# A change to a kernel

A Trainium2 kernel in raw Bass. Each change is traced through the code before it is run; then its result is given, and at the end why.

## The inputs

From the reference program:

~~~python
D_MODEL = 1024
BATCH = 1
SEQ = 256
DEPTH = 1
CHUNK = 64
Q_BLOCK = 128
SSM_WIDTH = D_MODEL // 2
SSM_GROUP = 16
SSM_GROUPS = SSM_WIDTH // SSM_GROUP
SSM_STATE = 64
ATT_HEADS = 4
ATT_SUB_DIM = 64
ATT_V_DIM = 2 * ATT_SUB_DIM
ATT_QK_WIDTH = ATT_HEADS * 2 * ATT_SUB_DIM
ATT_V_WIDTH = ATT_HEADS * ATT_V_DIM
IN_WIDTH = SSM_WIDTH + 2 * ATT_QK_WIDTH + ATT_V_WIDTH + 2 * D_MODEL
N_EXPERTS = 32
TOP_K = 4
D_EXPERT = D_MODEL
SWIGLU_ALPHA = 1.702
SWIGLU_LIMIT = 7.0
MOE_BLOCK = 256
RMS_EPS = 1e-6
kernel_name = "hybrid_s5_diffattn_moe_block"
~~~

The reference program's inputs, by name, type and shape:

~~~text
x: float32 [1, 256, 1024]
norm1_g: float32 [1, 1024]
w_in: float32 [1, 1024, 4096]
b_gate: float32 [1, 2048]
ssm_a_re: float32 [1, 32, 64]
ssm_a_im: float32 [1, 32, 64]
ssm_log_dt: float32 [1, 32]
ssm_b_re: float32 [1, 32, 64, 16]
ssm_b_im: float32 [1, 32, 64, 16]
ssm_c_re: float32 [1, 32, 16, 64]
ssm_c_im: float32 [1, 32, 16, 64]
ssm_d: float32 [1, 512]
ssm_w_glu: float32 [1, 512, 512]
ssm_b_glu: float32 [1, 512]
q_norm_g: float32 [1, 64]
k_norm_g: float32 [1, 64]
lambda_q1: float32 [1, 64]
lambda_k1: float32 [1, 64]
lambda_q2: float32 [1, 64]
lambda_k2: float32 [1, 64]
subln_g: float32 [1, 128]
w_proj_ssm: float32 [1, 512, 1024]
w_proj_att: float32 [1, 512, 1024]
w_out: float32 [1, 1024, 1024]
norm2_g: float32 [1, 1024]
w_router: float32 [1, 1024, 32]
b_router: float32 [1, 32]
w_up: float32 [1, 32, 1024, 2048]
b_up: float32 [1, 32, 2048]
w_down: float32 [1, 32, 1024, 1024]
b_down: float32 [1, 32, 1024]
~~~

## The kernel

This version passes the check below. Parts that the changes do not touch are left out, as marked.

~~~python
import math
from contextlib import ExitStack
import concourse.bass as bass
from concourse import mybir
ALU = mybir.AluOpType
ACT = mybir.ActivationFunctionType
F32 = mybir.dt.float32
I32 = mybir.dt.int32
U32 = mybir.dt.uint32
AX = mybir.AxisListType.X
P = 128
D = 1024
TOK = 256
TT = TOK // P
KT = D // P
G, PS, H = 32, 64, 16
GG = G // 2
S = G * H
L = P // H
NC = TOK // L
# ... lines 21 to 23 left out
CHUNK = 64
E, TOPK = 32, 4
SLOTS = 64
EXTRA = TOK * TOPK // (SLOTS + 1)
# ... lines 28 to 37 left out
LC = 3 * E
RING = 3
SEMS = """diag scale_ps ident a_in c_in b_in vec_in d_in lam_in dve_step pool_step x_sq x_var x_rs xn xT_ps xT dt aT_in
 aT_ps cT_ps trig sincos win_t cp_ready u_sb dram_out u_back q_sq v_sb qk_var qk_rs qk_tm wT_ps wT_sb
 kk_ps kk_sb kk_d m_zero m_in cp_zero U_ps U_sb st_ps st_sb sT_ps s_prev y_ps y_sb yT_ps gelu_sq
 gelu_w gelu_s yT glu_ps glu_s yg gate_sb qkT_ps qkT kz_fill score smax prob lam_e lam_n wt w_ps
# ... lines 44 to 50 stand in the diff
        KB = 256
        arena = ctx.enter_context(nc.sbuf_tensor("arena", [P, 207 * KB], F32))
        u_dram = nc.dram_tensor("u_scratch", (TOK, S), F32, kind="Internal").ap()
        table_dram = nc.dram_tensor("table_scratch", (P, 3), I32, kind="Internal").ap()
        def at(kb, *dims):
            n = 1
            for d in dims:
                n *= d
            o = int(kb * KB)
            v = arena[:, o:o + n]
            names = "abcd"[:len(dims)]
            if len(dims) > 1:
                v = v.rearrange(f"p ({' '.join(names)}) -> p {' '.join(names)}",
                                **{k: d for k, d in zip(names, dims)})
            return v
        UT, DT = KT // 2, KT // 4
        SHARED = UT - 2
        ORDER = (SHARED, *range(SHARED), SHARED + 1)
        ORDER_0 = tuple(range(UT))
        up_w = [[at(16 * j, 2, 2, D) for j in range(UT)] for _ in range(2)]
        up_w[1][SHARED:] = [at(kb, 2, 2, D) for kb in (104, 160)]
# ... lines 72 to 86 left out
        wg = at(68, 4, 4, P)
        u_tm = at(92, TT, S)
        S_sb = at(92, 4, 2, P)
        hx = at(96, TT, D)
# ... lines 91 to 93 left out
        oT = at(104, HEADS, TOK)
        o2 = at(108, HEADS, TOK)
        xnT = at(112, KT, TOK)
        xT = at(84, KT, TOK)
        diag = at(194, TT, P)
        x_scale = at(195, TOK)
        stream = [at(120 + 8 * i, 8, PIECE) for i in range(RING)]
        last_piece = at(112, 8, PIECE)
        gates = at(144, 16, TOK)
# ... lines 103 to 106 left out
        yg = at(160, 4, TOK)
        ge1, ge2 = at(160, L, 4, NC), at(164, L, 4, NC)
        o_rs = at(164, HEADS, TOK)
# ... lines 110 to 116 stand in the diff
        wTs = at(194, 2, 2, P)
        cTr, cTi = at(188, GG, H), at(189, GG, H)
        Pr, Pi = at(190, GG, 9), at(190.75, GG, 9)
# ... lines 120 to 125 left out
        yT = at(196, 4, TOK)
        ident = at(200, P)
        ones = at(200.5, P)
        ltri = at(201, P)
        iota = at(201.5, 5 * SLOTS)
        tq = at(202.75, TOK)
        tk = at(203.75, TOK)
        e0 = at(204.75, SLOTS)
# ... lines 134 to 145 left out
        g1 = sm(0, KT)
# ... lines 147 to 165 left out
        warm = sm(288, 1)
        hv = sm(454, TT)
        hrs = sm(456, TT)
        g2 = sm(458, KT)
        g2_rows = sm(466, KT)
# ... lines 171 to 175 left out
        hT = at(176, KT, TOK)
        bup = at(156, 2, 512)
        bdn = [at(142, 512), at(144, 512)]
        xg = at(192, KT, SLOTS)
        glu_t = at(136, 4 * P)
        lin_t = at(138, 4 * P)
        act_s = lin_t
        sig_t = at(140, 4 * P)
        actT = at(142, 4, 2, SLOTS)
# ... lines 185 to 193 stand in the diff
        gw_k = at(148, TT, E, TOPK)
        lg = at(152, TT, E)
        top_v = at(152.25, TT, 8)
# ... lines 197 to 199 left out
        rank = at(153.5, TT, E)
        cnt = at(153.75, E)
        ovf = at(153.875, E)
        ovt = at(154, E)
        cum = at(154.125, E)
# ... lines 205 to 211 stand in the diff
        table_i = at(152.75, 4).bitcast(I32)
        B = [ctx.enter_context(nc.psum_tensor(f"bank{i}", [P, 512], F32)) for i in range(8)]
        s = {n: ctx.enter_context(nc.semaphore(n)) for n in SEMS}
# ... lines 215 to 217 left out
        up_in = [[ctx.enter_context(nc.semaphore(f"up{i}_in")) for i in range(UT)]] * 2
        up_in[1] = up_in[0][:SHARED] + [ctx.enter_context(nc.semaphore(f"up{i}_in_odd")) for i in range(SHARED, UT)]
        dn_in = [[ctx.enter_context(nc.semaphore(f"dn{i}_in_{parity}")) for i in range(DT)]
                 for parity in ("even", "odd")]
        piece_used = ctx.enter_context(nc.semaphore("piece_used"))
        bup_in = [ctx.enter_context(nc.semaphore(f"bup_in_{parity}")) for parity in ("even", "odd")]
# ... lines 224 to 254 left out
        w_up, w_dn, b_up = a["w_up"][0], a["w_down"][0], a["b_up"][0]
# ... lines 256 to 260 left out
        def _(sp):
            def load_up_tile(b, e, parity, j):
                sp.dma_start(up_w[parity][j],
                             w_up[bass.ds(e, 1), 2 * P * j:2 * P * (j + 1), :]
                             .rearrange("o (p r) (h n) -> p (o r) h n", r=2, h=2)).then_inc(up_in[parity][j], 16)
            def load_dn(b, e, parity, j):
                sp.dma_start(dn_w[parity][j],
                             w_dn[bass.ds(e, 1), 4 * P * j:4 * P * (j + 1), :]
                             .rearrange("o (p r) n -> p (o r) n", p=P)).then_inc(dn_in[parity][j], 16)
            for t in range(TT):
                sp.dma_start(hx[:, t, :], a["x"][0, P * t:P * t + P, :]).then_inc(x_in[t], 16)
            sp.dma_start(g1, a["norm1_g"][0].rearrange("(k p) -> p k", p=P),
                         allow_slow_non_contiguous=True).then_inc(s["g1_in"], 16)
            for src, o in ((a["ssm_a_re"], 0), (a["ssm_a_im"], 1)):
                sp.dma_start(natA[0:GG, o, :], src[0].rearrange("(g t) p -> g (t p)", t=2))\
                  .then_inc(s["a_in"], 16)
            sp.dma_start(dts[0:GG], a["ssm_log_dt"][0].rearrange("(g t) -> g t", t=2))\
# ... lines 278 to 280 left out
            for i in (*range(21), PIECES - 1, *range(21, PIECES - 1)):
                if i == 12:
                    sp.wait_ge(s["m_zero"], 1)
                    sp.wait_ge(s["kk_d"], 1)
                    for t in range(L):
                        for q in range(4):
                            sp.dma_start(MM[H * t:H * t + H, 8 * q:8 * q + 8, H * t:P],
                                         KK[32 * q:32 * q + H].rearrange("p i t n -> p (i t) n")[:, :, 0:P - H * t])\
                                .then_inc(s["m_in"], 16)
                if i == PIECES - 1:
                    sp.wait_ge(piece_used, 16)
                elif i >= RING:
                    sp.wait_ge(piece_used, i - RING + 1)
                arrived = last_in if i == PIECES - 1 else slot_in[i % RING]
                for dst, src in piece(i):
                    sp.dma_start(dst, src).then_inc(arrived, 16)
                if i == 0:
                    for n, half in enumerate((a["ssm_c_re"], a["ssm_c_im"])):
                        for dup in range(2):
                            sp.dma_start(c_sb[:, n, :, dup, :],
                                         half[0].rearrange("g h p -> (g h) p").rearrange("(i q) p -> q i p", q=P))\
                              .then_inc(s["c_in"], 16)
                if i == 3:
                    for n, name in enumerate(("lambda_q1", "lambda_k1", "lambda_q2", "lambda_k2")):
                        sp.dma_start(lamrow[:, n, :], a[name][0:1, :].to_broadcast([P, SUB]))\
                          .then_inc(s["lam_in"], 16)
                if i == 4:
                    skip = a["ssm_d"][0:1, :].rearrange("o (i q n) -> o q i n", i=4, q=4)
                    for q in range(4):
                        sp.dma_start(dB[32 * q:32 * q + 32].rearrange("p i t h -> p i (t h)"),
                                     skip[:, q].to_broadcast([32, 4, 2 * H])).then_inc(s["d_in"], 16)
                if i == 5:
                    sp.dma_start(bgate, a["b_gate"][0].rearrange("(n p) -> p n", p=P),
                                 allow_slow_non_contiguous=True).then_inc(s["vec_in"], 16)
                    sp.dma_start(subg, a["subln_g"][0].rearrange("(p o) -> p o", o=1)).then_inc(s["vec_in"], 16)
                if i == 6:
                    for t in range(4):
                        sp.dma_start(bglu[32 * t:32 * t + 32],
                                     a["ssm_b_glu"][0][P * t:P * t + P].rearrange("(q r) -> r q", q=4),
                                     allow_slow_non_contiguous=True).then_inc(s["vec_in"], 16)
                if i == 7:
                    for t in range(2):
                        for dst, name in ((qg, "q_norm_g"), (kg, "k_norm_g")):
                            sp.dma_start(dst[64 * t:64 * t + 64], a[name][0].rearrange("(p o) -> p o", o=1))\
                              .then_inc(s["vec_in"], 16)
                if i == 16:
                    sp.wait_ge(s["y_ps"], 1)
                    sp.wait_ge(s["yT_ps"], 2)
                for k in ups_after.get(i, ()):
                    load_up_tile(0, 0, 0, k)
                for j in downs_after.get(i, ()):
                    load_dn(0, 0, 0, j)
            def load_bias(e, parity):
                v = b_up[bass.ds(e, 1), :].rearrange("o (h n c) -> o n h c", h=2, n=2)
# ... lines 335 to 347 stand in the diff
                sp.wait_ge(s["bup_used"], b)
                load_bias(following, 1 - parity)
            def load_up(b, e, parity, order=ORDER):
                for k in range(SHARED):
                    sp.wait_ge(s["up_used"], UT * b - UT + order.index(k) + 1)
                    load_up_tile(b, e, parity, k)
            def load_ahead(b, e, parity):
                sp.wait_ge(s["up_used"], UT * b - UT)
                for k in range(SHARED, UT):
                    load_up_tile(b, e, parity, k)
            def load_downs(b, e, parity):
                for j in range(DT):
                    sp.wait_ge(s["dn_used"], DT * b - 2 * DT + j + 1)
                    load_dn(b, e, parity, j)
# ... lines 362 to 368 stand in the diff
            load_downs(2, 2, 0)
            sp.wait_ge(s["table_in"], 16)
            fourth_last = sp.value_load(table_row[0:1, 2:3], min_val=E - 4, max_val=E + EXTRA - 3)
            last_b = fourth_last + 3
            with sp.Fori(2, TURN, 2) as b:
                this, after, later = expert_of(b), expert_of(b + 1), expert_of(b + 2)
                after_up = expert_of(b + 1)
                load_next_bias(b, after, 0)
                load_up(b, this, 0)
# ... lines 378 to 380 left out
                load_up(b + 1, after_up, 1)
# ... lines 382 to 384 left out
            load_up(TURN, expert_of(TURN), 0)
            load_ahead(TURN + 1, expert_of(TURN + 1), 1)
            with sp.Fori(TURN + 1, last_b, 2) as b:
                this, after, later = expert_of(b), expert_of(b + 1), expert_of(b + 2)
                after_up = expert_of(b + 1)
                load_next_bias(b, after, 1)
                load_up(b, this, 1)
                load_downs(b, this, 1)
                load_ahead(b + 1, after, 0)
                load_next_bias(b + 1, later, 0)
                load_up(b + 1, after_up, 0)
# ... lines 396 to 398 left out
            load_up(last_b, last, 1)
            load_downs(last_b, last, 1)
            for t in range(TT):
                for n in range(2):
                    sp.wait_ge(s["fin"], 2 * t + n + 1)
                    sp.dma_start(out[0, P * t:P * t + P, 512 * n:512 * n + 512],
                                 hx[:, t, 512 * n:512 * n + 512]).then_inc(s["fin_out"], 16)
            sp.wait_ge(s["fin_out"], 64)
        @block.gpsimd
        def _(pool):
            steps = [0]
            def link(ins):
                steps[0] += 1
                ins.then_inc(s["pool_step"], 1)
                pool.wait_ge(s["pool_step"], steps[0])
            pool.memset(warm, 0.0).then_inc(s["warm"], 1)
            pool.wait_ge(s["warm"], 1)
            pool.memset(ones, 1.0)
            link(pool.memset(ident, 0.0))
            pool.affine_select(out=ident, in_=ident, compare_op=ALU.not_equal, fill=1.0, base=0,
                               pattern=[[-1, P]], channel_multiplier=1).then_inc(s["ident"], 1)
            pool.memset(ltri, 1.0)
# ... lines 421 to 423 left out
            link(pool.affine_select(out=ltri, in_=ltri, compare_op=ALU.is_gt, fill=0.0, base=0,
                                    pattern=[[1, P]], channel_multiplier=-1))
            for half in range(2):
                lo = 64 * half
                for row in range(2):
                    q0, k0 = P * row, P * row + CHUNK
                    pool.affine_select(out=tq[lo:lo + 64, q0:q0 + CHUNK], in_=tq[lo:lo + 64, q0:q0 + CHUNK],
                                       compare_op=ALU.not_equal, fill=1.0, base=-row,
                                       pattern=[[0, CHUNK]], channel_multiplier=1)
                    last = pool.affine_select(out=tk[lo:lo + 64, k0:k0 + CHUNK],
                                              in_=tk[lo:lo + 64, k0:k0 + CHUNK],
                                              compare_op=ALU.not_equal, fill=-BIG, base=-row,
                                              pattern=[[0, CHUNK]], channel_multiplier=1)
                link(last)
# ... lines 438 to 444 stand in the diff
            pool.memset(CR[0:64, :, 1, :], 0.0)
            link(pool.memset(CI[0:64, :, 1, :], 0.0))
            pool.memset(CR[64:P, :, 0, :], 0.0)
# ... lines 448 to 451 left out
            for t in range(TT):
                for half in range(2):
                    o = (slice(None), slice(4 * half, 4 * half + 4), slice(P * t, P * t + P))
                    pool.tensor_tensor(xnT[o], xT[o],
                                       x_scale[:, P * t:P * t + P].unsqueeze(1).to_broadcast([P, 4, P]), ALU.mult)\
# ... lines 457 to 468 left out
            for t, lo in ((0, 64), (1, 0)):
                pool.tensor_copy(qz[lo:lo + 64, t], tq[lo:lo + 64].unsqueeze(1).to_broadcast([64, HEADS, TOK]))
                pool.tensor_copy(kz[lo:lo + 64, t], tk[lo:lo + 64].unsqueeze(1).to_broadcast([64, HEADS, TOK]))\
# ... lines 472 to 480 stand in the diff
            pool.dma_start(g2, a["norm2_g"][0].rearrange("(k p) -> p k", p=P),
                           allow_slow_non_contiguous=True).then_inc(s["wr_in"], 16)
            pool.dma_start(g2_rows.rearrange("p (j r) -> p j r", r=2),
                           a["norm2_g"][0].rearrange("(j p r) -> p j r", p=P, r=2),
                           allow_slow_non_contiguous=True).then_inc(s["wr_in"], 16)
            pool.wait_ge(s["out_ps"], 4)
# ... lines 487 to 491 left out
            pool.memset(iota[:, 4 * SLOTS:], 4.0 * TOK).then_inc(s["loop_z"], 1)
# ... lines 493 to 498 left out
        def _(pe):
# ... lines 500 to 509 left out
            for t in range(TT):
                pe.wait_ge(x_in[t], 16)
                for half in range(2):
                    transposes([(B[2 * t + half][:, P * k:P * k + P],
                                 hx[:, t, P * (4 * half + k):P * (4 * half + k) + P]) for k in range(4)])\
# ... lines 515 to 530 left out
            pe.matmul(B[7][:, 0:TOK], ones, diag.rearrange("p t n -> p (t n)"), start=True, stop=True)\
# ... lines 532 to 539 left out
            for i in range(2, 8):
                if i == 4:
                    pe.wait_ge(s["cT"], 1)
                for t in range(TT):
                    z_piece(i, xnT, 2 * (i // 2) + t, t)
            def gate_tile(n):
# ... lines 546 to 551 left out
                for k in range(KT):
                    last = pe.matmul(B[n % 2][:, 0:TOK], slot_of(i)[:, k, P * (n % 2):P * (n % 2) + P],
                                     xnT[:, k, :], start=(k == 0), stop=(k == KT - 1))
                last.then_inc(s["gate_ps"] if n % 2 == 0 else piece_used, 1)
# ... lines 556 to 572 left out
            for half in range(2):
                pe.wait_ge(s["wT_sb"], 5 + half)
# ... lines 575 to 608 left out
            def chunk_outputs():
                pe.wait_ge(s["m_in"], 16 * L * 4)
                for slot in range(4):
                    def o(q):
                        return B[6 + slot // 2][32 * q:32 * q + 32, 256 * (slot % 2):256 * (slot % 2) + 256]
                    for n, (prev, cc) in enumerate(((Spr, CR), (Spi, CI))):
                        for q in range(4):
                            i = 4 * slot + q
                            pe.matmul(o(q), prev[:, i, :], cc[:, i, :, H:H + P], start=(n == 0), stop=False,
                                      skip_group_check=True, tile_position=(0, 32 * q))
# ... lines 619 to 650 left out
            def values(u):
# ... lines 652 to 655 left out
                for j in range(t + 1):
                    last = pe.matmul(B[4 + h // 2][:, TOK * (h % 2) + P * t:TOK * (h % 2) + P * t + P],
# ... lines 658 to 660 left out
            def glu():
                pe.wait_ge(s["wg"], 1)
                pe.wait_ge(s["yT"], 2)
                for q2 in range(4):
                    for q in range(4):
                        last = pe.matmul(B[q2 // 2][:, TOK * (q2 % 2):TOK * (q2 % 2) + TOK],
                                         wg[:, q, q2, :],
# ... lines 668 to 687 left out
            for m in range(2):
                pe.wait_ge(s["o_sq"], m + 1)
                pe.matmul(B[2 + m][:, :], ones, o2[:, 2 * m:2 * m + 2, :],
# ... lines 691 to 693 left out
            for n in range(KT):
# ... lines 695 to 698 left out
                if n == 4:
                    pe.wait_ge(s["o_read"], 2)
                for q in range(4):
                    if n == 0 and q % 2 == 0:
                        pe.wait_ge(s["yg"], q // 2 + 1)
                    last = pe.matmul(B[n // 2][:, TOK * (n % 2):TOK * (n % 2) + TOK],
# ... lines 705 to 711 left out
            for n in range(KT):
                if n % 4 == 0:
                    piece_arrived(19 + n // 4)
                for q in range(4):
                    last = pe.matmul(B[4 + n // 2][:, TOK * (n % 2):TOK * (n % 2) + TOK],
# ... lines 717 to 722 left out
            pe.wait_ge(s["mixed"], 4)
            def up_bias(b, parity):
                pe.wait_ge(bup_in[parity], 16 * b + (16 if parity else 32))
                for h in range(2):
                    for n in range(2):
                        r = 64 * n + 32 * parity
                        last = pe.matmul(B[n][64 * h:64 * h + 64, :], e0[r:r + 1, :], bup[r:r + 1, h, :],
                                         start=True, stop=False, skip_group_check=True)
                last.then_inc(s["bup_used"], 1)
            def turn_h(t, half):
                pe.wait_ge(s["h"], 2 * t + half + 1)
                if t == 1:
                    pe.wait_ge(s["hT"], half + 1)
                transposes([(B[4 + half][:, P * k:P * k + P],
                             hx[:, t, P * (4 * half + k):P * (4 * half + k) + P]) for k in range(4)])\
                    .then_inc(s["hT_ps"], 1)
            def logits(t, half):
                pe.wait_ge(s["wr_g"], 1)
                pe.wait_ge(s["hT"], 2 * t + half + 1)
                for k in range(4 * half, 4 * half + 4):
                    last = pe.matmul(B[6 + t][:, 0:LC], hT[:, k, P * t:P * t + P], wr[:, k, :],
# ... lines 744 to 749 stand in the diff
                    c = i - 21
                    for k in range(4):
                        last = pe.matmul(B[2 * t + c // 2][:, :], mixT[:, 4 * (c % 2) + k, P * t:P * t + P],
                                         halves(i)[:, k, :], start=(c % 2 == 0 and k == 0),
                                         stop=(c % 2 == 1 and k == 3))
                    if c % 2 == 1:
                        last.then_inc(s["out_ps"], 1)
                    if t == 1 and c == 0:
                        turn_h(0, 0)
                        turn_h(0, 1)
                    elif t == 1 and c == 1:
                        logits(0, 0)
# ... lines 762 to 778 stand in the diff
                                         hx[:, t, 512 * n:512 * n + 512], start=(t == 0), stop=(t == TT - 1),
# ... lines 780 to 786 stand in the diff
                for t in range(TT):
                    for n in range(2):
                        r = slice(64 * n, 64 * n + 64)
                        product = pe.matmul(B[4 + 2 * t + n][:, :], swT[r, t, :], y_s[r, :], start=False,
                                            stop=last, skip_group_check=True)
                        if last:
                            product.then_inc(s["summed"], 1)
            def turn_weights():
                pe.wait_ge(s["gw"], 1)
                transposes([(B[3][0:E, P * t:P * t + P], gw[:, t, :]) for t in range(TT)]).then_inc(s["gT_ps"], 1)
            def weighted_biases():
                pe.wait_ge(s["gT"], 1)
                pe.wait_ge(s["bd_in"], 32)
                for t in range(TT):
                    for n in range(2):
                        last = pe.matmul(B[4 + 2 * t + n][:, :], gwT[:, P * t:P * t + P],
                                         bdn[n], start=True, stop=False,
                                         skip_group_check=True)
# ... lines 805 to 816 stand in the diff
                        for n in range(2):
                            for h in range(2):
                                last = pe.matmul(B[n][64 * h:64 * h + 64, :], xg[:, 2 * j + r, :],
# ... lines 820 to 826 stand in the diff
                    pe.wait_ge(s["ysb"], b)
                    scatter()
                pe.wait_ge(s["dsel"], b + 1)
                transposes([(B[3][:, P * t:P * t + P], selw[:, t, :]) for t in range(TT)])\
                    .then_inc(s["swt_ps"], 1)
                if not last_block:
                    gather(b + 2)
# ... lines 834 to 837 left out
                if not last_block:
                    pe.wait_ge(s["glu_sb"], b + 1)
                    up_bias(b + 1, 1 - parity)
                    turn_rows(b + 2)
                pe.wait_ge(s["aT2"], b + 1)
                for k in range(KT):
                    if k % 4 == 0:
                        pe.wait_ge(dn_in[parity][k // 4], 8 * b + (8 if parity else 16))
                    for n in range(2):
                        last = pe.matmul(B[3][64 * n:64 * n + 64, :], actT[:, k % 4, k // 4, :],
                                         dn_w[parity][k // 4][:, k % 4, 512 * n:512 * n + 512],
# ... lines 849 to 857 stand in the diff
            last_b = fourth_last + 3
            with pe.Fori(1, last_b, 2) as b:
                expert_block(b, 1)
# ... lines 861 to 865 left out
        def _(act):
            act.wait_ge(s["warm"], 1)
            act.activation(warm, warm, ACT.Sqrt)
            for t in range(TT):
                act.wait_ge(x_in[t], 16)
                act.activation(x_junk[:, t, :], hx[:, t, :], ACT.Square, accum_out=xs[:, t:t + 1])\
# ... lines 872 to 880 left out
            act.activation(x_scale, B[7][:, 0:TOK], ACT.Copy).then_inc(s["x_rs"], 1)
# ... lines 882 to 903 left out
            def gate(n):
                if n % 2 == 0:
                    act.wait_ge(s["gate_ps"], n // 2 + 1)
                else:
                    act.wait_ge(piece_used, 9 + n // 2)
                act.activation(gates[:, n, :], B[n % 2][:, 0:TOK],
# ... lines 910 to 947 left out
            def softmax(u):
# ... lines 949 to 952 left out
                for sub in range(2):
                    act.activation(probs(u, sub), B[2 + u % 2][:, TOK * sub:TOK * sub + P * (t + 1)], ACT.Exp,
# ... lines 955 to 963 left out
            def turned_w_glu():
                act.wait_ge(s["y_ps"], 2)
                act.wait_ge(slot_in[16 % RING], 16 * sum(len(piece(j)) for j in range(16 % RING, 17, RING)))
                for q in range(4):
                    last = act.activation(wg[:, q].rearrange("p c (t r) -> p c t r", t=4),
                                          pv(16)[:, q, :].rearrange("p (t c r) -> p c t r", t=4, c=4), ACT.Copy)
                last.then_inc(s["wg"], 1)
# ... lines 971 to 981 left out
            def glu_sigmoid():
                for q in range(4):
# ... lines 984 to 987 left out
                    act.activation(yg[:, q, :], B[q // 2][:, TOK * (q % 2):TOK * (q % 2) + TOK],
# ... lines 989 to 1007 left out
            squares(1)
            glu_sigmoid()
            act.wait_ge(s["o_var"], 1)
# ... lines 1011 to 1017 stand in the diff
                act.activation(hT[:, 4 * half:4 * half + 4, P * t:P * t + P],
                               B[4 + half][:, :].rearrange("p (k n) -> p k n", k=4),
                               ACT.Copy).then_inc(s["hT"], 1)
            def h_scale(t):
                act.wait_ge(s["h_var"], t + 1)
                act.activation(hrs[:, t:t + 1], hv[:, t:t + 1], ACT.Sqrt).then_inc(s["h_rs"], 1)
# ... lines 1024 to 1031 left out
            h_turned(1, 1)
            h_scale(1)
            act.wait_ge(s["top_e"], 1)
            for t in range(TT):
# ... lines 1036 to 1042 stand in the diff
                act.wait_ge(s["glu_sb"], b + 1)
                act.activation(sig_t, glu_t, ACT.Sigmoid, scale=ALPHA).then_inc(s["sig"], 1)
                act.wait_ge(s["swt_ps"], b + 1)
                act.activation(swT.rearrange("p a b -> p (a b)"), B[3][:, 0:2 * P], ACT.Copy)\
                    .then_inc(s["swT"], 1)
                if not last_block:
                    gathered_rows(b + 2)
                act.wait_ge(s["aT2_ps"], b + 1)
                act.activation(actT.rearrange("p a b c -> p (a b c)"), B[3][:, :], ACT.Copy)\
                    .then_inc(s["aT2"], 1)
# ... lines 1053 to 1059 stand in the diff
            last_b = fourth_last + 3
            with act.Fori(1, last_b) as b:
                expert_block(b)
            expert_block(last_b, last_block=True)
        @block.vector
        def _(dve):
            steps = [0]
            def link(ins):
                steps[0] += 1
                ins.then_inc(s["dve_step"], 1)
                dve.wait_ge(s["dve_step"], steps[0])
            TTo, TS, STT = dve.tensor_tensor, dve.tensor_scalar, dve.scalar_tensor_tensor
            def turned(t, half):
                dve.wait_ge(s["xT_ps"], 2 * t + half + 1)
                TTo(xT[:, 4 * half:4 * half + 4, P * t:P * t + P],
                    B[2 * t + half][:, :].rearrange("p (k n) -> p k n", k=4),
                    g1[:, 4 * half:4 * half + 4].unsqueeze(2).to_broadcast([P, 4, P]), ALU.mult)\
                    .then_inc(s["xT"], 1)
            dve.wait_ge(s["g1_in"], 16)
            for t in range(TT):
                for half in range(2):
                    turned(t, half)
                x_rms = xs[:, t:t + 1]
                dve.wait_ge(s["x_sq"], t + 1)
                link(TS(x_rms, x_rms, 1.0 / D, EPS, ALU.mult, ALU.add))
                dve.reciprocal(x_rms, x_rms).then_inc(s["x_var"], 1)
            dve.wait_ge(s["x_rs"], 2)
            for t in range(TT):
                last = TS(diag[:, t, :], ident, xr[:, t:t + 1], None, ALU.mult)
            last.then_inc(s["diag"], 1)
            dve.wait_ge(s["dt"], 1)
            dtb = dts[0:GG].unsqueeze(2).to_broadcast([GG, 2, PS])
# ... lines 1092 to 1099 left out
            link(TS(kk, pa[:, 3, :], 1 / (2 * math.pi), ROUND, ALU.mult, ALU.add))
            link(TS(kk, kk, ROUND, None, ALU.subtract))
            link(STT(r, kk, -TWO_PI_1, pa[:, 3, :], ALU.mult, ALU.add))
            link(STT(r, kk, -TWO_PI_2, r, ALU.mult, ALU.add))
            link(STT(r, kk, -TWO_PI_3, r, ALU.mult, ALU.add))
            link(TS(r, r, 3.1415925, -3.1415925, ALU.min, ALU.max))
            link(TS(rc, r, -1.0, None, ALU.mult))
            link(TTo(rc, rc, r, ALU.max))
            TS(rc, rc, -1.0, math.pi / 2, ALU.mult, ALU.add).then_inc(s["trig"], 1)
# ... lines 1109 to 1113 left out
            last.then_inc(s["cT"], 1)
            dve.wait_ge(s["cT"], 1)
            def cmul(outr, outi, ar, ai, br, bi, shape, room=scratch):
# ... lines 1117 to 1127 left out
                TTo(outr, t[0], t[1], ALU.subtract)
                link(TTo(outi, t[2], t[3], ALU.add))
            def per_pair(v, n):
                return v.unsqueeze(2).to_broadcast([P, GG, n])
# ... lines 1132 to 1147 left out
            link(TS(t2, Pr[:, :, 1], 1.0, None, ALU.subtract))
# ... lines 1149 to 1263 left out
            link(TTo(Spr[:, :, 1:], i0[:, :, w], i2[:, :, w], ALU.subtract))
# ... lines 1265 to 1267 left out
            def row_max(u):
# ... lines 1269 to 1272 left out
                link(dve.tensor_reduce(smx[:, u % 2, :], B[2 + u % 2][:, :].rearrange("p (s k) -> p s k", s=2)
                                       [:, :, 0:P * (t + 1)], AX, ALU.max))
                TS(nmx[:, u % 2, :], smx[:, u % 2, :], -SUB ** -0.5, None, ALU.mult).then_inc(s["smax"], 1)
            def difference(u):
# ... lines 1277 to 1283 left out
                link(TS(wu, probs(u, 1), rinv[:, u % 2, 1:2], None, ALU.mult))
                STT(wu, probs(u, 0), rinv[:, u % 2, 0:1], wu, ALU.mult, ALU.add).then_inc(s["wt"], 1)
# ... lines 1286 to 1290 left out
            for m in range(2):
# ... lines 1292 to 1294 left out
                link(TS(ge1[:, o], ge1[:, o], 0.044715, 1.0, ALU.mult, ALU.add))
# ... lines 1296 to 1308 left out
            for m in range(2):
                dve.wait_ge(s["o_ms"], m + 1)
                TS(o_rs[:, 2 * m:2 * m + 2, :].rearrange("p a b -> p (a b)"), B[2 + m][:, :],
                   1.0 / P, EPS, ALU.mult, ALU.add).then_inc(s["o_read"], 1)
            dve.wait_ge(s["o_read"], 2)
            dve.reciprocal(o_rs, o_rs).then_inc(s["o_var"], 1)
            link(TS(lamv[:, 5:6], subg, 1.0 - LAMBDA_INIT, None, ALU.mult))
            dve.wait_ge(s["o_rs"], 1)
            for m in range(2):
                last = STT(oT[:, 2 * m:2 * m + 2, :].rearrange("p a b -> p (a b)"), B[4 + m][:, :],
# ... lines 1319 to 1322 left out
            mf = mixT.rearrange("p n t -> p (n t)")
# ... lines 1324 to 1330 left out
            for f in range(4):
# ... lines 1332 to 1337 left out
                TTo(mf[:, 512 * f:512 * f + 512], mf[:, 512 * f:512 * f + 512], m, ALU.add)\
                    .then_inc(s["mixed"], 1)
            dve.wait_ge(s["wr_in"], 64)
            TTo(wr[:, :, 0:E], wr[:, :, 0:E], g2.unsqueeze(2).to_broadcast([P, KT, E]), ALU.mult)\
                .then_inc(s["wr_g"], 1)
            def h_add(t, n):
                dve.wait_ge(s["out_ps"], 2 * t + n + 1)
                TTo(hx[:, t, 512 * n:512 * n + 512], hx[:, t, 512 * n:512 * n + 512],
                    B[2 * t + n][:, :], ALU.add).then_inc(s["h"], 1)
            def h_variance(t):
                v = hv[:, t:t + 1]
                dve.wait_ge(s["h_sq"], 2 * t + 2)
                link(TTo(v, xs2[:, t, 0:1], xs2[:, t, 1:2], ALU.add))
                link(TS(v, v, 1.0 / D, EPS, ALU.mult, ALU.add))
                dve.reciprocal(v, v).then_inc(s["h_var"], 1)
            def best_of(t):
                dve.wait_ge(s["lg_ps"], t + 1)
                dve.wait_ge(s["h_rs"], t + 1)
                link(STT(lg[:, t, :], B[6 + t][:, 0:E], hrs[:, t:t + 1], brb, ALU.mult, ALU.add))
# ... lines 1357 to 1383 stand in the diff
                    last = TS(dst[:, t, :].rearrange("p (d n) -> p d n", d=copies),
                              iota[:, bass.ds(first, SLOTS)].unsqueeze(1).to_broadcast([P, copies, SLOTS]),
                              rank[:, t, bass.ds(e, 1)],
                              gw[:, t, bass.ds(e, 1)] if weighted else hrs[:, t:t + 1],
                              ALU.is_equal, ALU.mult)
                return last
            def gathered(nth):
                dve.wait_ge(s["xg_ps"], nth)
                TTo(xg.rearrange("p (n j) c -> p j n c", n=2),
                    B[2][:, :].rearrange("p (j n c) -> p j n c", j=4, n=2),
# ... lines 1394 to 1400 stand in the diff
                    one_hot(selg, *after, False).then_inc(s["sel"], 1)
                dve.wait_ge(s["up_used"], UT * b + UT)
                for n in range(2):
                    v = B[n][:, :].rearrange("p (j r two) -> p two r j", r=4, two=2)
                    glu_n, lin_n = [w.rearrange("p (r n j) -> p n r j", r=4, n=2)[:, n] for w in (glu_t, lin_t)]
                    TS(glu_n, v[:, 0], LIMIT, None, ALU.min)
                    last = TS(lin_n, v[:, 1], LIMIT, -LIMIT, ALU.min, ALU.max)
                last.then_inc(s["glu_sb"], 1)
                dve.wait_ge(s["glu_sb"], b + 1)
                STT(lin_t, lin_t, 1.0, glu_t, ALU.add, ALU.mult).then_inc(s["gated"], 1)
                dve.wait_ge(s["gated"], b + 1)
                dve.wait_ge(s["sig"], b + 1)
# ... lines 1413 to 1419 stand in the diff
                last = TS(top_w[:, t, 0:TOPK], top_w[:, t, 0:TOPK], xr[:, t:t + 1], None, ALU.mult)
            link(last)
            for t in range(TT):
                last = TTo(gw_k[:, t], one_k[:, t], top_w[:, t, 0:TOPK].unsqueeze(1).to_broadcast([P, E, TOPK]),
                           ALU.mult)
            link(last)
# ... lines 1426 to 1432 stand in the diff
            link(dve.tensor_tensor_scan(cum, ones[:, 0:E], ovf, 0.0, ALU.mult, ALU.add))
            link(TS(before, cum, iop, None, ALU.is_le))
            dve.tensor_reduce(tabf[:, 0:1], before, AX, ALU.add)
            link(TTo(ovt, before, ovf, ALU.mult))
            link(dve.tensor_reduce(tabf[:, 1:2], ovt, AX, ALU.add))
            link(TS(tabf[:, 3:4], iop, 0.0, None, ALU.is_lt))
            link(TS(tabf[:, 4:5], iop, float(E), tabf[:, 3:4], ALU.add, ALU.mult))
            link(TTo(tabf[:, 0:1], tabf[:, 0:1], tabf[:, 4:5], ALU.add))
            link(TS(tabf[:, 5:6], tabf[:, 0:1], float(E), 4.0 * SLOTS, ALU.is_ge, ALU.mult))
            link(TS(tabf[:, 0:1], tabf[:, 0:1], float(E - 1), None, ALU.min))
            link(TTo(tabf[:, 1:2], iop, tabf[:, 1:2], ALU.subtract))
            link(TS(tabf[:, 1:2], tabf[:, 1:2], 1.0, float(SLOTS), ALU.add, ALU.mult))
            link(TS(tabf[:, 3:4], tabf[:, 3:4], -1.0, 1.0, ALU.mult, ALU.add))
            link(TTo(tabf[:, 1:2], tabf[:, 1:2], tabf[:, 3:4], ALU.mult))
            link(TS(tabf[:, 1:2], tabf[:, 1:2], 0.0, 3.0 * SLOTS, ALU.max, ALU.min))
            link(TTo(tabf[:, 1:2], tabf[:, 1:2], tabf[:, 5:6], ALU.max))
            link(TS(tabf[:, 2:3], cum[:, E - 1:E], 0.5, 0.5 * E + 0.25, ALU.mult, ALU.add))
            link(TS(tabf[:, 2:3], tabf[:, 2:3], ROUND, None, ALU.add))
            link(TS(tabf[:, 2:3], tabf[:, 2:3], ROUND, 2.0, ALU.subtract, ALU.mult))
            link(TS(tabf[:, 2:3], tabf[:, 2:3], 4.0, None, ALU.subtract))
# ... lines 1453 to 1455 left out
            dve.tensor_copy(gwT[0:E], B[3][0:E, 0:TOK]).then_inc(s["gT"], 1)
# ... lines 1457 to 1460 left out
            def entry(b):
                return [dve.value_load(table_row[0:1, bass.ds(3 * b + n, 1)], min_val=0, max_val=m)
                        for n, m in ((0, E - 1), (1, 4 * SLOTS))]
# ... lines 1464 to 1466 left out
            for t in range(TT):
                for n in range(2):
                    dve.wait_ge(s["summed"], 2 * t + n + 1)
                    TTo(hx[:, t, 512 * n:512 * n + 512], hx[:, t, 512 * n:512 * n + 512],
                        B[4 + 2 * t + n][:, :], ALU.add).then_inc(s["fin"], 1)
_INS = ["x", "norm1_g", "w_in", "b_gate", "ssm_a_re", "ssm_a_im", "ssm_log_dt", "ssm_b_re", "ssm_b_im",
        "ssm_c_re", "ssm_c_im", "ssm_d", "ssm_w_glu", "ssm_b_glu", "q_norm_g", "k_norm_g", "lambda_q1",
        "lambda_k1", "lambda_q2", "lambda_k2", "subln_g", "w_proj_ssm", "w_proj_att", "w_out", "norm2_g",
        "w_router", "b_router", "w_up", "b_up", "w_down", "b_down"]
def kernel(**inputs):
# ... lines 1477 to 1485 left out
    out = nc.dram_tensor("out_y", (1, TOK, D), F32, kind="ExternalOutput").ap()
# ... lines 1487 to 1489 left out
~~~

## The check

Each version is built for the chip and then run in the instruction-level simulator with its race detector on. The run must end, and the outputs must be finite and agree with the reference within bounds. A version can fail by a data race, a semaphore race, a deadlock, NaN or inf, wrong values, a read of memory that it has not written, or a refusal by the build. The simulator fills memory that was never written with NaN and refuses most reads of bytes that still belong to an earlier tile.

## Change 1, to the kernel above

~~~diff
--- before.py
+++ after.py
@@ -44,7 +44,7 @@
  w_sb oT_ps o_sq o_ms o_var o_rs oT ps_ssm ps_att mixed h h_sq h_var h_rs wr_g hT_ps hT lg_ps top_e
  top_x gw rk_ps gT_ps gT bd_in bias_ps table_in table sel xr_ps xrow xg_ps xg swt_ps swT glu_sb
  sig act aT2_ps aT2 ysb summed up_used dn_used bup_used dsel fin fin_out wr_in loop_z u_turn
- wg gated cT g1_in gate_ps out_ps rank routed o_read warm""".split()
+ wg gated cT g1_in gate_ps out_ps rank routed o_read row_used warm""".split()
 def mixer_and_experts(nc, a, out):
     ctx = ExitStack()
     with ctx:
@@ -110,7 +110,7 @@
         v_tm = at(168, TT, AW)
         qz = at(172, 2, HEADS, TOK)
         kz = at(180, 2, HEADS, TOK)
-        mixT = at(168, KT, TOK)
+        mixT = at(144, KT, TOK)
         mtmp = at(176, 2, 2 * TOK)
         prob = at(188, 2, 2 * TOK)
         wmix = at(192, 2, TOK)
@@ -185,9 +185,8 @@
         y_s = at(144, 4 * P)
         selw = at(146, TT, P)
         swT = at(147, TT, P)
-        selg = at(149, TT, SLOTS)
-        R1 = at(192, LC)
-        R2 = at(192.5, LC)
+        selg = at(197.5, TT, SLOTS)
+        R1 = at(192, TT * E)
         wr = at(193, KT, LC)
         brb = at(196, E)
         one_k = at(196.25, TT, E, TOPK)
@@ -205,7 +204,8 @@
         before = at(154.25, E)
         tabf = at(154.375, 16)
         gwT = at(155, TOK)
-        h_junk = [[at(146, 512), at(148, 512)], [at(150, 512), at(198, 512)]]
+        h_junk = at(198, 512)
+        iota_e = at(197.25, E)
         xrow = at(198, 4 * P)
         table_row = at(150, 3 * P).bitcast(I32)
         top_i = at(152.625, TT * 8).bitcast(U32).rearrange("p (t n) -> p t n", t=TT)
@@ -335,13 +335,14 @@
                 for n in range(2):
                     r = 64 * n + 32 * parity
                     sp.dma_start(bup[r:r + 1], v[:, n]).then_inc(bup_in[parity], 16)
+            sp.wait_ge(s["mixed"], 4)
+            load_up_tile(1, 1, 1, SHARED + 1)
             sp.wait_ge(s["out_ps"], 3)
             load_bias(0, 0)
             load_bias(1, 1)
             load_dn(1, 1, 1, 1)
             sp.wait_ge(s["out_ps"], 4)
             load_up_tile(1, 1, 1, SHARED)
-            load_up_tile(1, 1, 1, SHARED + 1)
             sp.wait_ge(s["lg_ps"], 2)
             load_dn(1, 1, 1, 0)
             def load_next_bias(b, following, parity):
@@ -362,7 +363,16 @@
             def expert_of(b):
                 return sp.value_load(table_row[0:1, bass.ds(3 * b, 1)], min_val=0, max_val=E - 1)
             load_next_bias(1, 2, 1)
-            load_up(1, 1, 1, ORDER_0)
+            for r in range(2):
+                if r == 0:
+                    sp.wait_ge(s["row_used"], 1)
+                else:
+                    sp.wait_ge(s["up_used"], 1)
+                sp.dma_start(up_w[1][0][:, r], w_up[1, 0:2 * P, :].rearrange("(p r) (h n) -> r p h n", r=2, h=2)[r])\
+                    .then_inc(up_in[1][0], 16)
+            for k in range(1, SHARED):
+                sp.wait_ge(s["up_used"], k + 1)
+                load_up_tile(1, 1, 1, k)
             for j in range(SHARED, UT):
                 sp.wait_ge(s["up_used"], j + 1)
                 load_up_tile(2, 2, 0, j)
@@ -438,7 +448,7 @@
             for n in range(4):
                 last = pool.memset(e0[32 * n:32 * n + 1, :], 1.0)
             link(last)
-            pool.iota(iota, pattern=[[1, 5 * SLOTS]], base=0, channel_multiplier=0,
+            pool.iota(iota, pattern=[[1, 5 * SLOTS]], base=1, channel_multiplier=0,
                       allow_small_or_imprecise_dtypes=True)
             link(pool.iota(iop, pattern=[[0, 1]], base=-E, channel_multiplier=1,
                            allow_small_or_imprecise_dtypes=True))
@@ -472,9 +482,8 @@
                     .then_inc(s["kz_fill"], 1)
                 pool.wait_ge(s["kz_fill"], t + 1)
             pool.wait_ge(s["yg"], 2)
+            pool.iota(iota_e, pattern=[[1, E]], base=0, channel_multiplier=0, allow_small_or_imprecise_dtypes=True)
             link(pool.memset(wr, 0.0))
-            pool.memset(R1, 0.0)
-            link(pool.memset(R2, 0.0))
             pool.dma_start(wr[:, :, 0:E], a["w_router"][0].rearrange("(k p) n -> p k n", p=P))\
                 .then_inc(s["wr_in"], 16)
             pool.dma_start(brb, a["b_router"][0:1, :].to_broadcast([P, E])).then_inc(s["wr_in"], 16)
@@ -744,6 +753,20 @@
                                      start=(k == 0), stop=(k == KT - 1))
                 if half == 1:
                     last.then_inc(s["lg_ps"], 1)
+            def ranks(t):
+                o = B[6]
+                pe.wait_ge(s["routed"], t + 1)
+                if t == 0:
+                    pe.matmul(o[:, E:2 * E], ones, R1[:, 0:E], start=True, stop=False, skip_group_check=True)
+                    pe.matmul(o[:, 0:E], ltri, R1[:, 0:E], start=False, stop=True, skip_group_check=True)\
+                        .then_inc(s["rk_ps"], 1)
+                else:
+                    pe.matmul(o[:, E:2 * E], ltri, R1[:, E:], start=False, stop=True, skip_group_check=True)\
+                        .then_inc(s["rk_ps"], 1)
+                    for u in range(TT):
+                        last = pe.matmul(B[7][:, 0:E], ones, R1[:, E * u:E * u + E], start=(u == 0), stop=(u == 1),
+                                         skip_group_check=True)
+                    last.then_inc(s["rk_ps"], 1)
             for t in range(TT):
                 for i in range(21, PIECES):
                     piece_arrived(i)
@@ -762,17 +785,25 @@
                         logits(0, 1)
                     elif t == 1 and c == 2:
                         turn_h(1, 0)
+                        ranks(0)
             logits(1, 0)
-            pe.wait_ge(s["h"], 2)
+            turn_h(1, 1)
             up_bias(0, 0)
-            turn_h(1, 1)
             logits(1, 1)
-            pe.wait_ge(s["routed"], 1)
-            o = B[6][:, 0:LC]
-            pe.matmul(o, ltri, R1, start=True, stop=False)
-            pe.matmul(o, ones, R2, start=False, stop=True).then_inc(s["rk_ps"], 1)
+            def gather_first(t):
+                pe.wait_ge(s["sel"], t + 1)
+                for k in range(KT):
+                    n, j, r = k // 4, k // 2 % 2, k % 2
+                    o = B[2][:, :].rearrange("p (j n c) -> p j n c", j=4, n=2)[:, k % 4, n]
+                    last = pe.matmul(o, hx[:, t, 512 * n + 256 * j:512 * n + 256 * j + 256]
+                                     .rearrange("q (p r) -> q r p", r=2)[:, r], selg[:, t, :],
+                                     start=(t == 0 and k == 0), stop=(t == TT - 1), skip_group_check=True)
+                if t == TT - 1:
+                    last.then_inc(s["xg_ps"], 1)
+            gather_first(0)
+            ranks(1)
             def gather(nth):
-                pe.wait_ge(s["sel"], nth)
+                pe.wait_ge(s["sel"], nth + 1)
                 for t in range(TT):
                     for n in range(2):
                         last = pe.matmul(B[2][64 * n:64 * n + 64, :], selg[:, t, :],
@@ -780,7 +811,7 @@
                                          skip_group_check=True)
                 last.then_inc(s["xr_ps"], 1)
             def turn_rows(nth):
-                pe.wait_ge(s["xrow"], nth)
+                pe.wait_ge(s["xrow"], nth - 1)
                 transposes([(B[2][:, P * j:P * j + P], xrow[:, P * j:P * j + P]) for j in range(4)])\
                     .then_inc(s["xg_ps"], 1)
             def scatter(last=False):
@@ -805,12 +836,10 @@
                 last.then_inc(s["bias_ps"], 1)
             def expert_block(b, parity, first=False, last_block=False):
                 pe.wait_ge(s["xg"], b + 1)
-                if first:
-                    turn_weights()
                 order = ORDER_0 if first else ORDER
                 for j in order:
                     if j < SHARED:
-                        pe.wait_ge(up_in[parity][j], 16 * b + 16)
+                        pe.wait_ge(up_in[parity][j], 16 * b + (32 if j == 0 and not first else 16))
                     else:
                         pe.wait_ge(up_in[parity][j], 8 * b + (8 if parity else 16))
                     for r in range(2):
@@ -820,7 +849,11 @@
                                                  up_w[parity][j][:, r, h, 512 * n:512 * n + 512],
                                                  start=False, stop=(j == order[-1] and r == 1),
                                                  skip_group_check=True)
+                        if first and j == 0 and r == 0:
+                            last.then_inc(s["row_used"], 1)
                     last.then_inc(s["up_used"], 1)
+                    if first and j == 1:
+                        turn_weights()
                 if first:
                     weighted_biases()
                 else:
@@ -849,9 +882,7 @@
                                          start=(k == 0), stop=(k == KT - 1), skip_group_check=True)
                     if k % 4 == 3:
                         last.then_inc(s["dn_used"], 1)
-            pe.wait_ge(s["rank"], 1)
-            gather(1)
-            turn_rows(1)
+            gather_first(1)
             expert_block(0, 0, first=True)
             pe.wait_ge(s["table_in"], 16)
             fourth_last = pe.value_load(table_row[0:1, 2:3], min_val=E - 4, max_val=E + EXTRA - 3)
@@ -1011,7 +1042,9 @@
             act.activation(o_rs, o_rs, ACT.Sqrt).then_inc(s["o_rs"], 1)
             def h_square(t, half):
                 act.wait_ge(s["h"], 2 * t + half + 1)
-                act.activation(h_junk[t][half], hx[:, t, 512 * half:512 * half + 512],
+                if t + half > 0:
+                    act.wait_ge(s["h_sq"], 2 * t + half)
+                act.activation(h_junk, hx[:, t, 512 * half:512 * half + 512],
                                ACT.Square, accum_out=xs2[:, t, half:half + 1]).then_inc(s["h_sq"], 1)
             def h_turned(t, half):
                 act.wait_ge(s["hT_ps"], 2 * t + half + 1)
@@ -1036,7 +1069,7 @@
                 act.activation(top_w[:, t, 0:TOPK], top_v[:, t, 0:TOPK], ACT.Exp,
                                bias=xs[:, t:t + 1], accum_out=xr[:, t:t + 1]).then_inc(s["top_x"], 1)
             def gathered_rows(nth):
-                act.wait_ge(s["xr_ps"], nth)
+                act.wait_ge(s["xr_ps"], nth - 1)
                 act.activation(xrow.rearrange("q (j r p) -> q j r p", j=2, r=2),
                                B[2][:, :].rearrange("q (j p r) -> q j r p", j=2, r=2), ACT.Copy).then_inc(s["xrow"], 1)
             def expert_block(b, last_block=False):
@@ -1053,7 +1086,6 @@
                 act.wait_ge(s["dn_used"], DT * b + DT)
                 act.activation(y_s, B[3][:, :], ACT.Copy).then_inc(s["ysb"], 1)
             act.wait_ge(s["loop_z"], 1)
-            gathered_rows(1)
             expert_block(0)
             act.wait_ge(s["table_in"], 16)
             fourth_last = act.value_load(table_row[0:1, 2:3], min_val=E - 4, max_val=E + EXTRA - 3)
@@ -1357,27 +1389,27 @@
                 link(dve.max(top_v[:, t, :], lg[:, t, :]))
                 link(dve.max_index(top_i[:, t, :], top_v[:, t, :], lg[:, t, :]))
                 link(dve.tensor_copy(top_f[:, t, :], top_i[:, t, :]))
-                link(TTo(one_k[:, t], iota[:, 0:E].unsqueeze(2).to_broadcast([P, E, TOPK]),
+                link(TTo(one_k[:, t], iota_e.unsqueeze(2).to_broadcast([P, E, TOPK]),
                          top_f[:, t, 0:TOPK].unsqueeze(1).to_broadcast([P, E, TOPK]), ALU.is_equal))
-                link(dve.tensor_reduce(R1[:, E * t:E * t + E], one_k[:, t], AX, ALU.add))
+                dve.tensor_reduce(R1[:, E * t:E * t + E], one_k[:, t], AX, ALU.add).then_inc(s["routed"], 1)
             h_add(0, 0)
             h_add(0, 1)
             h_variance(0)
             h_add(1, 0)
+            def ranked(t):
+                dve.wait_ge(s["rk_ps"], t + 1)
+                STT(rank[:, t], B[6][:, E * t:E * t + E], 1.0, R1[:, E * t:E * t + E], ALU.add, ALU.mult)\
+                    .then_inc(s["rank"], 1)
+                dve.wait_ge(s["rank"], t + 1)
+                TS(selg[:, t, :], iota[:, 0:SLOTS], rank[:, t, 0:1], hrs[:, t:t + 1], ALU.is_equal, ALU.mult)\
+                    .then_inc(s["sel"], 1)
             best_of(0)
-            link(dve.tensor_copy(R2[:, E:2 * E], R1[:, 0:E]))
+            ranked(0)
             h_add(1, 1)
             h_variance(1)
             best_of(1)
-            TTo(R2[:, 2 * E:], R1[:, 0:E], R1[:, E:2 * E], ALU.add).then_inc(s["routed"], 1)
+            ranked(1)
             TS(xs, top_v[:, :, 0], -1.0, None, ALU.mult).then_inc(s["top_e"], 1)
-            dve.wait_ge(s["rk_ps"], 1)
-            o = B[6][:, 0:LC]
-            link(STT(rank.rearrange("p t e -> p (t e)"), o[:, 0:TT * E], 1.0, R1[:, 0:TT * E],
-                     ALU.add, ALU.mult))
-            link(dve.tensor_copy(cnt, o[:, 2 * E:]))
-            TS(rank, rank, 1.0, None, ALU.subtract).then_inc(s["rank"], 1)
-            dve.wait_ge(s["rank"], 1)
             def one_hot(dst, e, first, weighted):
                 copies = 2 if weighted else 1
                 for t in range(TT):
@@ -1394,7 +1426,10 @@
                     g2_rows.rearrange("p (n j) -> p j n", n=2).unsqueeze(3).to_broadcast([P, 4, 2, SLOTS]),
                     ALU.mult).then_inc(s["xg"], 1)
             def expert_block(b, this, after):
-                dve.wait_ge(s["xr_ps"], b + 1)
+                if this is None:
+                    dve.wait_ge(s["xg_ps"], 1)
+                else:
+                    dve.wait_ge(s["xr_ps"], b)
                 if this is not None:
                     one_hot(selw, *this, True).then_inc(s["dsel"], 1)
                 if after is not None:
@@ -1413,7 +1448,9 @@
                 TTo(act_s, lin_t, sig_t, ALU.mult).then_inc(s["act"], 1)
                 if after is not None:
                     gathered(b + 2)
-            one_hot(selg, 0, 0, False).then_inc(s["sel"], 1)
+            gathered(1)
+            dve.wait_ge(s["rk_ps"], 3)
+            link(dve.tensor_copy(cnt, B[7][:, 0:E]))
             dve.wait_ge(s["top_x"], 2)
             link(dve.reciprocal(xr, xr))
             for t in range(TT):
@@ -1426,7 +1463,6 @@
             dve.tensor_reduce(gw, gw_k, AX, ALU.add).then_inc(s["gw"], 1)
             dve.wait_ge(s["gw"], 1)
             one_hot(selw, 0, 0, True).then_inc(s["dsel"], 1)
-            gathered(1)
             link(TS(ovf, cnt, float(SLOTS), None, ALU.is_gt))
             link(STT(ovf, cnt, 2.0 * SLOTS, ovf, ALU.is_gt, ALU.add))
             link(STT(ovf, cnt, 3.0 * SLOTS, ovf, ALU.is_gt, ALU.add))
~~~

### Trace

1. Hunks in order.
- SEMS gains `row_used`.
- `mixT` moves from 168 to 144. `selg` moves to 197.5, `R1` shrinks to TT*E, `R2` goes, `h_junk` becomes one buffer at 198, and `iota_e` is new at 197.25.
- SP loads `up_w[1][3]` after `mixed` 4. It splits the block-1 load of tile 0 into two DMAs.
- Pool: `iota` base 1, new `iota_e`, no memsets of R1/R2.
- PE: `ranks(t)` on B6/B7, `gather_first(t)` on B2, removed waits on `h` 2 and `rank`, shifted `sel`/`xrow` counts, `up_in` wait 32, moved `turn_weights`.
- ACT: serialised `h_square`, shifted `xr_ps`, no `gathered_rows(1)`.
- DVE: `ranked(t)`, early `selg`, moved `gathered(1)`, `cnt` from B7.

2. Does `mixT` at 144 collide? It holds 8*256 floats, 8 KiB, 144 to 152, inside `gates` (144 to 160). DVE mixing writes `mf[:, 512*f...]`, which sits on gates 2f and 2f+1. If the first mixing pass reads those same gates, it is an in-place elementwise product. The pairing stands in left-out lines, so nothing there shows a fault. Later users of 144 to 152 are `bdn[1]`, `y_s`, `selw`, `swT`, `gw_k` and `table_row`. `bdn[0]` at 142 lies in the last stream slot (136 to 144), and Pool prints `pool.wait_ge(s["out_ps"], 4)` before its left-out tail; `selw` and `gw_k` are written by DVE after `h_add(1, 1)`, which waits on `out_ps` 4. `h_junk` at 146 to 152 would have collided, and it has moved.

3. `up_w[1][3]` spans 160 to 176 and is loaded after `mixed` 4. Old tenants include `yg`, `o_rs`, `ge1`, `ge2`, `v_tm` and part of `qz`. All feed the projections whose PSUM results the mixing reads, so `mixed` 4 follows their last reads. `mtmp` and `hT` start at 176. Clean.

4. The tail of 192 to 200. `R1` 192 to 192.25, `wr` 193 to 196 (768 floats), `brb` 196 to 196.125, `one_k` 196.25 to 197.25, `iota_e` 197.25 to 197.375, `selg` 197.5 to 198, `h_junk`/`xrow` 198 to 200, then `ident`. None overlap, except `xg` (192 to 194) over `R1` and `wr`. `gathered(1)` writes `xg` after `xg_ps` 1, which PE posts after `ranks(1)` and `logits(1, 1)`. The Trainium skill's TensorE page states that matmuls complete in program order, so those reads are over. DVE's own reads of R1 ended before `sel` 2. `yT` (196 to 200) is past by `yg` 2, the wait in front of `iota_e` and of the `brb` DMA.

5. Who writes `iota_e` before `best_of(0)` reads it? Pool issues the iota, then `link(pool.memset(wr, 0.0))`, then the DMAs on `wr_in`; DVE waits `wr_in` 64. The queue is strict FIFO and each core does the iota's share before its memset share, whose completion over all cores is awaited. Ordered. R1's two halves are each written by `tensor_reduce` before `routed` 1 and 2, so losing the memset leaves nothing unwritten.

6. Values of rank. Formerly (o+1)*R1-1 against iota from 0; now (o+1)*R1 against iota from 1. A token outside an expert gives 0, which matches no entry from 1 upward. Block offset `first`=64 meets value 65, the 65th token. The sentinel part from 4*SLOTS is still memset to 1024. The old identity use, `one_k`, reads `iota_e` with base 0. Consistent.

7. B6 in `ranks`. Wait `routed` 1: `best_of(0)` has read B6. The `ones` product goes to columns 32..63 with start=True, clearing the bank's bits; the `ltri` product to 0..31 with start=False overwrites, since the bits are clear. `ranks(1)` adds `ltri`·R1[:,E:] onto 32..63, whose bits are set. Hence t=1 gets the count of t=0 plus its own prefix. Does PE write B6 while `ranked(0)` reads it? `routed` 2 follows `best_of(1)`, which follows DVE's wait on `rank` 1. No. B7 gets the sum for `cnt` after `best_of(1)` read it; `rk_ps` reaches 3, and `cnt` waits for 3. `weighted_biases` later restarts B4 to B7 after `gT`, which DVE posts after the linked `cnt` copy.

8. Deadlock at `ranks(0)`, inside t=1, c=2? DVE needs `out_ps` 3 (posted at c=1), `lg_ps` 1 (posted at c=1) and `h_rs` 1. ACT's `h_scale(0)` call is left out; `best_of(0)` precedes `h_add(1, 1)` in DVE order in both versions, so its prerequisites on PE are already issued: at most `out_ps` up to 3 and `hT_ps` up to 3. `turn_h(1, 1)` then waits `h` 4, needing `ranked(0)` (rk_ps 1) and `out_ps` 4, both posted. No cycle.

9. Removed `pe.wait_ge(s["h"], 2)` guarded B0/B1 for `up_bias(0, 0)`. It now follows `turn_h(1, 1)`, which waits `h` 4, stronger. B2 for `gather_first(0)`: `h` 3 was awaited in `turn_h(1, 0)`. B3 for `turn_weights`: `h` 4. Covered.

10. `gather_first` layout. k=4n+2j+r goes to view slot [k%4, n]; the stationary operand is features 512n+256j+2p+r. `gathered` maps j'=2j+r, n to xg row 4n+2j+r=k, so xg[:,2J+r] holds feature 256J+2p+r, the row of `up_w[J][:, r]`. Only t=0,k=0 starts; others overwrite on cleared bits, and t=1 accumulates. Nothing else touches B2 between the two calls. `hx` t=0 is final by `h` 2, t=1 by `h` 4.

11. Counts. `sel`: 2 after the first gather; block 0 adds 3; `gather(2)` waits 3. `xr_ps`: `gather(2)` posts 1; `gathered_rows(2)` waits 1; `turn_rows(2)` waits `xrow` 1 and posts `xg_ps` 2, which `gathered(2)` awaits. DVE block 0 overwrites `selg` after `xg_ps` 1; block 1 waits `xr_ps` 1, meaning `gather(2)` finished; block b waits b, after gather(b+1). Right at each trip.

12. Tile 0 of block 1. `row_used` is posted on the fourth matmul of r=0, `up_used` 1 on r=1's last, distinct instructions. SP overwrites row 0, then row 1, after these. `up_in[1][0]` is the same semaphore as `up_in[0][0]`: 16, then 48, then 64. Waits: first 16, b=1 gives 48, b=2 gives 64. With two DMAs in flight only the full 48 is waited for, which the Trainium skill's DMA page requires. Block 2's load waits `up_used` 6 (ORDER index 1), past block 1's use of tile 0. The source `[r]` view is [p, h, n], matching [P, 2, D]. Tile 1 waits `up_used` 2, as before.

13. `turn_weights` after j=1 waits `gw`. DVE reaches it through `gathered(1)`, `rk_ps` 3 and `top_x` 2, all fed earlier; ACT no longer waits on a first `xr_ps`. `h_square` (1,1) waits `h_sq` 3, so the shared junk is ordered.

14. Every traced suspicion closes. The riskiest new access is `mixT` over `gates` while products are formed, resting on left-out mixing lines; the most intricate printed one, the split load of tile 0, is closed by `row_used`, `up_used` 1 and the 16b+32 wait. The forecast is a pass.

Verdict before the run: it passes the check (chance of passing: 86 in 100).

### Result

The version passed the check. It also gave the right result on a Trainium2 chip.

## Why change 1 passed

A near version failed with a data race:

~~~text
PsumBankConflict: PSUM bank conflict (core 0): DVE READ(bank6) and the earlier PE WRITE(bank6) both use PSUM bank 6, partitions 0-31, and nothing orders them: the earlier instruction is PE instruction #623 and engine DVE is only synchronized with PE instructions through #622.
Prior Instruction I-1606 :  PE Matmult out=[dt.float32@bank6_set+64:[[512, 128], [1, 32]]] in=[dt.float32@arena_set+49184:[[52992, 128], [1, 32]], dt.float32@arena_set+51328:[[52992, 128], [1, 128]]] start_tensor_calc=False stop_tensor_calc=True tile_size=(128, 128) tile_position=(0, 0)  update:S[rk_ps]++1
[cut]
~~~

From that version to this one (the hunks that bear on the fault; 3 others are left out):

~~~diff
--- before.py
+++ after.py
@@ -758,14 +758,14 @@
                 pe.wait_ge(s["routed"], t + 1)
                 if t == 0:
-                    pe.matmul(o[:, E:LC].rearrange("p (d e) -> p d e", d=2), ones,
-                              R1[:, 0:E].unsqueeze(1).to_broadcast([P, 2, E]), start=True, stop=False,
-                              skip_group_check=True)
-                    pe.matmul(o[:, 0:E], ltri, R1[:, 0:E], start=True, stop=True, skip_group_check=True)\
+                    pe.matmul(o[:, E:2 * E], ones, R1[:, 0:E], start=True, stop=False, skip_group_check=True)
+                    pe.matmul(o[:, 0:E], ltri, R1[:, 0:E], start=False, stop=True, skip_group_check=True)\
                         .then_inc(s["rk_ps"], 1)
                 else:
                     pe.matmul(o[:, E:2 * E], ltri, R1[:, E:], start=False, stop=True, skip_group_check=True)\
                         .then_inc(s["rk_ps"], 1)
-                    pe.matmul(o[:, 2 * E:LC], ones, R1[:, E:], start=False, stop=True, skip_group_check=True)\
-                        .then_inc(s["rk_ps"], 1)
+                    for u in range(TT):
+                        last = pe.matmul(B[7][:, 0:E], ones, R1[:, E * u:E * u + E], start=(u == 0), stop=(u == 1),
+                                         skip_group_check=True)
+                    last.then_inc(s["rk_ps"], 1)
             for t in range(TT):
                 for i in range(21, PIECES):
@@ -1451,5 +1451,5 @@
             gathered(1)
             dve.wait_ge(s["rk_ps"], 3)
-            link(dve.tensor_copy(cnt, B[6][:, 2 * E:LC]))
+            link(dve.tensor_copy(cnt, B[7][:, 0:E]))
             dve.wait_ge(s["top_x"], 2)
             link(dve.reciprocal(xr, xr))
~~~

Easiest to break: `ranked(1)`, which reads B6 after `dve.wait_ge(s["rk_ps"], t + 1)`, that is at 2. `rk_ps` reaches 2 on the `ltri` product of `ranks(1)`, and PE then goes straight on to the count products. What keeps this safe is their target, `pe.matmul(B[7][:, 0:E], ones, ...`: DVE reads bank 6 while PE writes bank 7. B7 is free because `routed` 2 follows the read of it in `best_of(1)`, and `cnt` is copied only after `rk_ps` 3.

The near version wrote that count to `o[:, 2 * E:LC]`, still bank 6. The message prints it: a write at bank 6, offset 64 = 2E, 32 columns, updating `rk_ps`, PE #623, with DVE synchronised only through #622. The DVE read is not named; it is likely the `rank` STT of `ranked(1)`, with #622 the `ltri` product. The columns differ, 32..63 against 64..95, yet the message counts the bank as one. The Trainium skill's PSUM page agrees: two engines on one bank and quadrant collide even at disjoint columns. The near version on a chip: not run.

Within B6, `start=False` on the `ltri` product of t=0 keeps the has_written bits of 32..63 for the later add.

The trace in hindsight. The forecast was right. Step 7 decides it, but only in part: it asks whether PE writes B6 during `ranked(0)` and has `cnt` wait for 3; it never asks what PE writes while `ranked(1)` reads B6 at `rk_ps` 2. The change of bank answers that. Step 11, "block 0 adds 3": block 0 adds 1, which takes `sel` from 2 to 3; the wait at 3 is right. Step 14 calls `mixT` over `gates` the riskiest access; the near run broke on B6. Steps 2 and 8 rested on left-out lines (the mixing reads, the `h_scale(0)` call); the pass settles both for this program. Recounted and right: 48 and 64 in step 12, 6 for block 2's load, `h` 3 and 4 in step 9.

To carry over. When a group of matmuls is split so that an early increment releases a reader, check which PSUM bank the matmuls after that increment write. Disjoint columns of the reader's bank still conflict where the two accesses share a quadrant.
